# A change to a kernel

A Trainium2 kernel in raw Bass. Each change is traced through the code before it is run; then its result is given, and at the end why.

## The inputs

From the reference program:

~~~python
D_MODEL = 1024
BATCH = 1
SEQ = 512
DEPTH = 2
RMS_EPS = 1e-6
LN_EPS = 1e-5
MIX_WIDTH = D_MODEL
POOL_WIDTH = MIX_WIDTH // 2
POOL_WINDOWS = (2, 4, 8, 16)
POOL_GROUPS = len(POOL_WINDOWS)
POOL_GROUP_DIM = POOL_WIDTH // POOL_GROUPS
SSM_WIDTH = MIX_WIDTH - POOL_WIDTH
SSM_GROUP_DIM = 16
SSM_GROUPS = SSM_WIDTH // SSM_GROUP_DIM
SSM_STATE = 64
DT_MIN = 0.001
DT_MAX = 0.1
CONV_CHANNELS = D_MODEL
CONV_KERNEL = 31
N_EVEN = (DEPTH + 1) // 2
N_ODD = DEPTH // 2
HEAD_DIM = 64
D_FF = 2816
ROPE_THETA = 10000.0
NORM_EPS = 1e-6
NEG_INF = -1e30
A_HEADS = 4
A_VDIM = 2 * HEAD_DIM
A_OUT = A_HEADS * A_VDIM
A_QBLOCK = 128
A_SIZES = (2 * A_HEADS * HEAD_DIM, 2 * A_HEADS * HEAD_DIM, A_OUT)
A_COLS = sum(A_SIZES)
B_HEADS = 8
B_DIM = B_HEADS * HEAD_DIM
B_W_RANK = 64
B_A_RANK = 64
B_G_RANK = 128
B_GN_EPS = 64e-5
B_SIZES = (B_DIM, B_DIM, B_DIM, B_W_RANK, B_A_RANK, B_G_RANK)
B_COLS = sum(B_SIZES)
AB_COLS = A_COLS + B_COLS
C_HEADS = 8
C_KV_GROUPS = 2
CMP_BLOCK = 32
def setup_inputs(seed=0):
    out = dict(first_inputs(seed))
    for name, value in second_inputs(seed + 1).items():
        if name != "x":
            out[name + "_2"] = value
    return out
def setup_inputs(seed=0):
    import zlib
    import numpy as np
    out = dict(_drawn_inputs(seed))
    spreads = {}
    factors = {'ssm_a_re': 64.0,
     'conv_ln_b': 4.896,
     'ffa_norm_2': 4.165,
     'ffb_norm_2': 5.979,
     'diff_subln_2': 21.805,
     'rwkv_a0_2': 3.754,
     'rwkv_kk_2': 5.02,
     'rwkv_ka_2': 2.889,
     'rwkv_lnw_2': 33.538,
     'rwkv_lnb_2': 34.207,
     'nsa_pe_k_2': 64.0,
     'nsa_pe_v_2': 34.576,
     'mlstm_conv_b_2': 64.0,
     'mlstm_ig_b_2': 64.0,
     'mlstm_norm_2': 64.0,
     'final_norm_2': 7.474,
     'ssm_b_re': 2.973,
     'ssm_b_im': 2.998,
     'ssm_c_re': 2.967,
     'ssm_c_im': 2.964,
     'cd_w_in_2': 4.65,
     'cd_w_out_2': 3.624,
     'nsa_w1_k_2': 8.0,
     'nsa_w2_k_2': 8.0,
     'nsa_w1_v_2': 5.131,
     'nsa_w2_v_2': 3.847,
     'mlstm_conv_w_2': 8.0,
     'mlstm_fg_b_2': 8.0}
    for name, (base, spread) in spreads.items():
        noise = np.random.default_rng([zlib.crc32(name.encode()), seed]).standard_normal(out[name].shape)
        drawn = base * np.exp(spread * noise) if base else spread * noise
        out[name] = jnp.asarray(drawn.astype(out[name].dtype))
    for name, factor in factors.items():
        out[name] = (out[name] * factor).astype(out[name].dtype)
    return out
~~~

## The kernel

This version passes the check below. Parts that the changes do not touch are left out, as marked.

~~~python
from contextlib import ExitStack
import math
import numpy as np
import concourse.bass as bass
from concourse import mybir
F32 = mybir.dt.float32
FR = mybir.dt.float32r
I32 = mybir.dt.int32
ACT = mybir.ActivationFunctionType
ALU = mybir.AluOpType
AX = mybir.AxisListType.X
MUL, ADD, SUB, MAX, MIN = ALU.mult, ALU.add, ALU.subtract, ALU.max, ALU.min
P = 128
T = 512
# ... lines 15 to 44 left out
class Count:
    def __init__(self, sem):
        self.sem, self.n, self.value = sem, 0, {}
    def up(self, *names, by=1):
        self.n += by
        for name in names:
            self.value[name] = self.n
        return self.sem, by
# ... lines 53 to 63 left out
class Waits:
    def __init__(self, e, own):
        self.e, self.own, self.met = e, own, {}
    def wait_ge(self, sem, value):
        if value > self.met.get(sem.name, 0):
            self.met[sem.name] = value
            self.e.wait_ge(sem, value)
class Done:
    def then_inc(self, sem, by):
        return self
class Counting:
    def wait_ge(self, sem, value):
        return None
# ... lines 77 to 82 left out
    def activation(self, out, in_, func, bias=0.0, scale=1.0, accum_out=None):
        return Done()
# ... lines 85 to 100 left out
class Pair:
    def __init__(self, hi, lo):
        self.hf, self.h = hi
        self.lf, self.l = lo
    def part(self, f):
# ... lines 106 to 108 left out
class Kernel:
    def __init__(self, nc, io, ctx):
        self.nc, self.io = nc, io
        def sem(name):
            return ctx.enter_context(nc.semaphore(name))
        self.sems = [sem(n) for n in ("tensor_sums", "vector_out", "scalar_out", "gpsimd_out")]
        inputs = ("consts", "consts1", "params", "x0", "x1", "x2", "x3", "ssm_bc", "pool_w", "w2a2", "g2", "nsa_w2")
        moved = ["raw0", "raw1", "shuffle", "out", "lag_zeros", "lags_out", "lags_in"]
        moved += [f"{n}{tl}" for n in ("u_out", "u_in", "y_out", "y_in") for tl in range(4)]
        self.dma_sems = {n: sem(f"{n}_landed") for n in inputs + tuple(moved)}
        self.prm = ctx.enter_context(nc.sbuf_tensor("prm", [P, NCOL], F32))
        self.cst = ctx.enter_context(nc.sbuf_tensor("cst", [P, NCONST], F32))
        self.base = (nc.sbuf_base + 31) // 32 * 32
        self.total = 53215 - NCOL - NCONST - 160
        mem = self.mem = ctx.enter_context(nc.sbuf_tensor("mem", [P, self.total], F32))
        assert nc.sbuf_base == self.base + 4 * self.total
        self.parts = {}
        self.ps = ctx.enter_context(nc.psum_tensor("ps", [P, 8, 512], F32))
        self.u_dram = nc.dram_tensor("u_dram", (4, P, 8, 64), F32, kind="Internal").ap()
        self.y_dram = nc.dram_tensor("y_dram", (8, 16, 32, 64), F32, kind="Internal").ap()
        self.lag_dram = nc.dram_tensor("lag_dram", (32, 16, 256), F32, kind="Internal").ap()
        self.scratch = [nc.dram_tensor(f"scratch{i}", (4, 32, 32, 32), F32, kind="Internal").ap() for i in range(2)]
        self.x = mem[:, 0:4096].rearrange("p (k t) -> p k t", k=8)
        self.hmem = mem[:, 4096:12288]
        self.h = self.pairs(4096, 8192, 8)
        at = 12288
        self.raws = [mem[:, at + i * SLOT:at + (i + 1) * SLOT] for i in range(NR)]
        at += NR * SLOT
        self.wts = [Pair(self.split(at + 2 * i * SLOT, SLOT), self.split(at + (2 * i + 1) * SLOT, SLOT))
                    for i in range(NH)]
        at += 2 * NH * SLOT
        self.nb_at = at
        self.nb = [mem[:, at + i * T:at + (i + 1) * T] for i in range(4)]
        self.sq, self.ss, self.rstd = self.nb[0:2], self.nb[2], self.nb[3]
        self.nb01 = mem[:, at:at + 2 * T]
        at += 4 * T
        self.rT, self.gg = mem[:, at:at + 4], mem[:, at + 8:at + 16]
        self.area = at + 16
        self.weights, self.first = weight_order(io)
        self.even, self.odd, self.hidden, self.ab, self.cd = Even(self), Odd(self), Hidden(self), Ab(self), Cd(self)
        self.restart(Guess)
    def restart(self, kind):
        old = self.counts if kind is Count else None
        self.counts = {}
# ... lines 153 to 156 left out
        self.P, self.V, self.A, self.G = (self.counts[n] for n in "PVAG")
# ... lines 158 to 171 left out
    def cc(self, name, i=0, n=None):
        n = dict(CONSTS)[name] if n is None else n
        return self.cst[:, CC[name] + i:CC[name] + i + n]
    def acc(self, *name):
        return self.ps[:, self.bank.get(name if len(name) > 1 else name[0], 0), :]
# ... lines 177 to 179 left out
    def take(self, w, name, emptied_by, bank=None):
        if bank is None:
            bank = self.cycle[self.at % len(self.cycle)]
            self.at += 1
        if bank in self.held:
            count, last = self.held[bank]
            w.wait_ge(*count[last])
        self.held[bank] = (emptied_by, name)
        self.bank[name] = bank
        return self.ps[:, bank, :]
# ... lines 190 to 193 left out
class Area:
    def __init__(self, K, top=0):
        self.K, self.top = K, top
# ... lines 197 to 207 left out
def weight_order(io):
    out, first = [], {}
    def rows(name, which, n=1024, at=0, i=None, gpsimd=False):
# ... lines 211 to 216 left out
    first[0] = len(out)
# ... lines 218 to 221 left out
    first[1] = len(out)
# ... lines 223 to 227 left out
        first[s] = len(out)
# ... lines 229 to 236 left out
    first[4] = len(out)
# ... lines 238 to 244 left out
    first[7] = len(out)
# ... lines 246 to 260 left out
def mm(e, out, l, r, start, stop):
    return e.matmul(out, l, r, start=start, stop=stop, skip_group_check=True)
# ... lines 263 to 269 left out
def tt(w, out, a, b, op, *names):
    w.wait_ge(*w.own.now)
    w.e.tensor_tensor(out, a, b, op).then_inc(*w.own.up(*names))
# ... lines 273 to 337 left out
        acc = K.take(w, (name, o), emptied_by)
# ... lines 339 to 362 left out
def square_scalar(K, w, s, k, ss, sq, scale=1.0):
# ... lines 364 to 378 left out
    acc = K.take(w, ("ms", s), K.V)
# ... lines 380 to 382 left out
    acc = K.take(w, ("msT", s), K.V)
    for t in range(NT):
        done = mm(w.e, acc[:, t:t + 1], K.ss[:, t * P:(t + 1) * P], K.cc("ones", 0, 1), True, True)
# ... lines 386 to 395 left out
def enter_vector(K, w, s, columns=False):
# ... lines 397 to 401 left out
def enter_scalar(K, w, s, columns=False):
# ... lines 403 to 423 left out
def out_vector(K, w, s, chunks, nxt, gain, factor=None):
# ... lines 425 to 447 left out
NG, NCH, LC = 32, 64, 8
class Even:
    def __init__(self, K):
        m = Area(K)
        at = K.area + m.top
        self.In = m.flat(4096).rearrange("p (g d h) -> p g d h", g=NG, d=LC)
        self.toeplitz = self.In.rearrange("p g d h -> p g (d h)")
        tmp = m.flat(4096)
        self.tmp = tmp.rearrange("p (g d h) -> p g d h", g=NG, d=LC)
        self.InT = tmp.rearrange("p (g n) -> p g n", g=NG)
        self.s5 = tmp[:, 0:2048]
        self.pool_w = tmp[:, 2048:2560]
        self.y2 = K.pairs(at, at + 8 * T, 8)
        self.C = m.flat(9 * 512).rearrange("p (g d h) -> p g d h", g=NG, d=9)
        at = K.area + m.top
        self.cos, self.sin = m.flat(2048), m.flat(2048)
        self.us2 = K.pairs(at, at + 4 * T, 4)
        self.ctmp = K.mem[:, at:at + 2304].rearrange("p (g d h) -> p g d h", g=16, d=9)
        self.us = m.tiles(4)
        self.z = self.us.rearrange("p q t -> p (q t)")
        small = m.flat(1888)
        self.v = [small[:, 32 * i:32 * i + 32] for i in range(24)]
        self.powers = [small[:, 768 + 288 * i:1056 + 288 * i].rearrange("p (d g) -> p d g", d=9) for i in range(2)]
        self.q = [small[:, 1344 + 256 * i:1600 + 256 * i].rearrange("p (d g) -> p d g", d=8) for i in range(2)]
        self.pooled = [small[:, 0:512], small[:, 512:1024]]
        self.gate = small[:, 1024:1536]
        self.turned, self.crossed = small[:, 0:512], small[:, 512:1024]
        self.mag8 = small[:, 1856:1888]
        self.dt, self.mag, self.co, self.si, self.angle, self.turn = self.v[0], self.v[1], self.v[2], self.v[3], \
            self.v[9], self.v[10]
        late = K.cst[:, LATE:NCONST]
        bc = late[:, 0:2048]
        self.bc = bc
        self.b1, self.b2, self.c1, self.c2 = (bc[:, 512 * i:512 * i + 512].rearrange("p (g h) -> p g h", g=NG)
                                              for i in range(4))
        self.u = bc.rearrange("p (g c) -> p g c", g=NG)
        self.ys = bc.rearrange("p (q i c) -> p q i c", q=4, i=LC)
        high = m.tiles(5)
        self.y = [late[:, 2048 + T * i:2048 + T * i + T] for i in range(3)] + [high[:, i, :] for i in range(5)]
        self.lags = K.nb01.rearrange("p (a n) -> p a n", a=8)
    def part(self, a, tl):
# ... lines 489 to 492 left out
    E, e = K.even, w.e
# ... lines 494 to 504 left out
        acc = K.take(w, ("InT", n), K.A)
# ... lines 506 to 514 left out
        done = mm(e, accs[a // 4][32 * q:32 * q + 32, a % 4 * P:a % 4 * P + P],
                  E.In[:, g, 0:2, :].rearrange("p d h -> p (d h)"),
                  E.C[:, g, 0:8, :].rearrange("p d h -> p (d h)"), True, True)
# ... lines 518 to 531 left out
        acc = K.take(w, ("mixed", o), K.V)
# ... lines 533 to 542 left out
    E, e = K.even, w.e
# ... lines 544 to 551 left out
        done = mm(e, crossed[64:128, cols], E.InT[:, g, 0:64], E.u[:, g, :], True, True)
    done.then_inc(*K.P.up(("arrived", tl), ("exchanged", tl)))
def state_out_tensor(K, w, tl):
    E, e = K.even, w.e
    acc = K.take(w, ("s5", tl), K.A)
# ... lines 557 to 561 left out
        done = mm(e, acc[:, 64 * i + 1:64 * i + 64], E.C[:, g, 1:9, :].rearrange("p d h -> p (d h)"),
                  E.z[:, 64 * g:64 * g + 63], False, True)
# ... lines 564 to 580 left out
    E = K.even
# ... lines 582 to 592 left out
    E = K.even
# ... lines 594 to 615 left out
def even_powers(K, w):
    E = K.even
# ... lines 618 to 622 left out
    for n in (1, 2, 4):
        t = tmp[:, 0:32 * n].rearrange("p (d g) -> p d g", d=n)
        ar, ai = b(pr[:, n, :], [P, n, NG], 1), b(pi[:, n, :], [P, n, NG], 1)
# ... lines 626 to 660 left out
    E = K.even
# ... lines 662 to 682 left out
def even_scan(K, w, tl):
    E = K.even
    z, co, si = (E.part(a, tl) for a in (E.z, E.cos, E.sin))
    turned, crossed = E.turned, E.crossed
# ... lines 687 to 698 left out
    E = K.even
    w.wait_ge(*K.P["even_u", o])
    acc, factor = positions(K.acc("even_u", o)), positions(K.rstd)
# ... lines 702 to 704 left out
    E = K.even
# ... lines 706 to 709 left out
    E = K.even
# ... lines 711 to 731 left out
    E = K.even
# ... lines 733 to 788 left out
    E = K.even
# ... lines 790 to 796 left out
    E = K.even
# ... lines 798 to 806 left out
    E, e = K.even, w.e
# ... lines 808 to 874 left out
    E, e = K.even, w.e
# ... lines 876 to 881 left out
    E, e = K.even, w.e
# ... lines 883 to 909 left out
class Odd:
    def __init__(self, K):
        m = Area(K)
        g = m.flat(2 * PADW).rearrange("p (k n) -> p k n", k=2)
        self.g = [g[:, 0, :], g[:, 1, :]]
        self.pads = g[:, :, 0:30]
        self.c = m.tiles(8)
        self.z = m.tiles(8)
        self.vb = [m.tiles(2), m.tiles(2)]
        self.sum = m.flat(T)
        self.prods = [m.flat(T) for _ in range(2)]
        self.mean, self.factor = self.vb[0][:, 0, :], self.vb[0][:, 1, :]
        at = K.area + m.top
        self.y2 = m.pairs(8)
        self.diags = [K.mem[:, at + P * i:at + P * i + P] for i in range(3 * ND)]
    def diag(self, o, k):
        return self.diags[o % 3 * ND + k - NV]
def odd_tensor(K, w):
    E, e = K.odd, w.e
# ... lines 929 to 952 left out
    for k in range(8):
        w.wait_ge(*K.A["deviation", k])
        mm(e, var, K.cc("ones"), K.sq[k % 2], k == 0, k == 7).then_inc(
# ... lines 956 to 960 left out
    E = K.odd
    acc = K.take(w, ("taps", o), K.V)
# ... lines 963 to 965 left out
        done = mm(w.e, acc, E.diag(o, k), E.g[o % 2][:, k:k + T], k == NV, k == 30)
    done.then_inc(*K.P.up(("taps", o)))
def total_tensor(K, w, o):
    w.wait_ge(*K.V["conv", o])
    mm(w.e, K.acc("total"), K.cc("ones"), K.odd.c[:, o, :], o == 0, o == 7).then_inc(
        *K.P.up(*(["total"] if o == 7 else [])))
def conv_vector(K, w, o, first, last):
    E = K.odd
# ... lines 974 to 985 left out
def odd_vector(K, w):
    E = K.odd
    c = K.first[1]
    enter_vector(K, w, 1)
    for o in range(8):
# ... lines 991 to 1002 left out
        if o == 0:
            w.wait_ge(*K.G["pads"])
# ... lines 1005 to 1044 left out
def diags_scalar(K, w, o):
    E = K.odd
    if o > 2:
        w.wait_ge(*K.P["taps", o - 3])
    for k in range(NV, 31):
        w.e.activation(E.diag(o, k), K.cc("ident"), ACT.Copy, scale=K.pc("conv_w", 31 * o + k)).then_inc(*K.A.up())
    K.A.also(("diags", o))
def odd_z_scalar(K, w, o):
    E = K.odd
    w.wait_ge(*K.V["odd_z", o])
    w.e.activation(E.z[:, o, :], E.z[:, o, :], ACT.Silu).then_inc(*K.A.up(("odd_z", o)))
def odd_scalar(K, w):
    E, e = K.odd, w.e
    c = K.first[1]
    w.wait_ge(*K.V["even_y2", 7])
    e.dma_start(K.cst[:, LATE:NCONST], K.io["consts1"]).then_inc(*K.counts["consts1"].up("landed", by=16))
# ... lines 1061 to 1088 left out
    for k in range(9):
        if k < 8:
            w.wait_ge(*K.V["ln", k])
            e.activation(E.c[:, k, :], E.c[:, k, :], ACT.Silu, bias=K.pc("ln_b", k), scale=K.pc("ln_g", k)).then_inc(
                *K.A.up(("ln", k)))
        if k:
            w.wait_ge(*K.V["odd_y", k - 1])
            e.activation(E.y2[k - 1].h, E.c[:, k - 1, :], ACT.Copy).then_inc(*K.A.up(("odd_y2", k - 1)))
# ... lines 1097 to 1102 left out
        square_scalar(K, w, 3, o, K.ss, K.sq, scale=K.pc("final_norm", o))
def odd_gpsimd(K, w):
    E = K.odd
# ... lines 1106 to 1110 left out
class Hidden:
    def __init__(self, K):
        m = Area(K)
        self.hid = m.pairs(FF)
        self.rstd1 = K.mem[:, K.area + m.top - T:K.area + m.top]
# ... lines 1116 to 1119 left out
    up = linear(K, w, ("up", s), FF, 8, K.h, h_ready, K.V)
# ... lines 1121 to 1138 left out
def swiglu_vector(K, w, s, nxt, gain):
# ... lines 1140 to 1144 left out
    for o in range(FF):
# ... lines 1146 to 1148 left out
        if o > 2:
            w.wait_ge(*K.G["hid", s, o - 3])
# ... lines 1151 to 1156 left out
        w.wait_ge(*K.G["factor", s, o])
        tt(w, t, K.acc(("up", s), o), t, MUL, (("up", s), o))
    out_vector(K, w, s, lambda o: c + 2 * FF + 3 * o + 2, nxt, gain, 0.5)
def swiglu_scalar(K, w, s, nxt, gain):
# ... lines 1161 to 1164 left out
    for o in range(FF):
# ... lines 1166 to 1171 left out
        w.e.activation(K.hidden.hid[o].h, t, ACT.Copy).then_inc(*K.A.up(("hid", s, o)))
    out_scalar(K, w, s, lambda o: c + 2 * FF + 3 * o + 2, nxt, gain)
def swiglu_gpsimd(K, w, s, nxt):
    w.wait_ge(*K.A["rstd", ("ms", s)])
    for o in range(FF):
        t = K.nb[o % 3]
        w.wait_ge(*K.A["silu", s, o])
        w.e.tensor_tensor(t, t, K.rstd, MUL).then_inc(*K.G.up(("factor", s, o)))
        w.wait_ge(*K.A["hid", s, o])
        w.e.tensor_tensor(K.hidden.hid[o].l, t, K.hidden.hid[o].hf, SUB).then_inc(*K.G.up(("hid", s, o)))
    out_gpsimd(K, w, s, lambda o: K.first[s] + 2 * FF + 3 * o + 2, nxt)
NC = 16
class Attention:
    def __init__(self, m):
        self.pr = [m.flat(T) for _ in range(8)]
        self.st = [m.flat(4) for _ in range(16)]
        self.pt = [m.flat(T) for _ in range(6)]
def rope_tensor(K, w, name, o, raw, n):
    acc = K.take(w, (name, "turned", o), K.V)
    w.wait_ge(*K.A[name, o])
    mm(w.e, acc[:, 0:n], K.cc("rot"), raw[:, 0:n], True, True).then_inc(*K.P.up((name, "turned", o)))
def rope_scalar(K, w, name, o, raw, n):
    w.wait_ge(*K.P[name, o])
    w.e.activation(raw[:, 0:n], K.acc(name, o)[:, 0:n], ACT.Copy).then_inc(*K.A.up((name, o)))
def rope_vector(K, w, name, o, dst, tmp, n, cos, sin):
    raw, prod = tmp[0][:, 0:n], tmp[1][:, 0:n]
    w.wait_ge(*K.A[name, o])
    tt(w, dst, raw, cos, MUL)
    w.wait_ge(*K.P[name, "turned", o])
# ... lines 1201 to 1203 left out
    acc = K.acc("score", name)
# ... lines 1205 to 1213 left out
def transpose_tensor(K, w, name, pr, n, ready):
    acc = K.take(w, ("pt", name), K.A)
    w.wait_ge(*ready)
    nb = (n + P - 1) // P
    for t in range(nb):
        wd = min(P, n - t * P)
        done = tr(K, w.e, acc[0:wd, t * P:(t + 1) * P], pr[:, t * P:t * P + wd])
    done.then_inc(*K.P.up(("pt", name)))
def transpose_scalar(K, w, name, pt, n):
    rows, cols = (P, n) if n >= P else (n, P)
    w.wait_ge(*K.P["pt", name])
    w.e.activation(pt[0:rows, 0:cols], K.acc("pt", name)[0:rows, 0:cols], ACT.Copy).then_inc(
        *K.A.up(("pt", name)))
class Ab:
    def __init__(self, K):
        m = Area(K)
        self.AR = m.flat(4 * 1024).rearrange("p (a t c s) -> p a t c s", a=4, t=NT, c=2)
        at = K.area + m.top
        self.BK = m.flat(4 * 1024).rearrange("p (a t c s) -> p a t c s", a=4, t=NT, c=2)
        self.N = self.BK.rearrange("p a t c s -> p (a t c s)").rearrange("p (a c k) -> p a c k", a=4, c=NC)
        self.y2b = K.pairs(at, at + 4 * T, 4)
        self.vf = m.tiles(4)
# ... lines 1236 to 1245 left out
        spare = m.flat(1056)
        self.wa = self.g2 = m.flat(T)
        raw = m.flat(2 * (T + 1))
        self.raw = [raw[:, 0:T + 1], raw[:, T + 1:2 * T + 2]]
# ... lines 1250 to 1267 left out
        self.dg = [K.nb[0][:, P * i:P * i + P] for i in range(3)]
        self.rs = K.nb[3]
        self.G = H[:, 0:4096].rearrange("p (a c k) -> p a c k", a=4, c=NC)
# ... lines 1271 to 1277 stand in the diff
    def rk(self, a):
        return self.AR[:, a, :, 1, :]
    def al(self, a):
        return self.AR[:, a, :, 0, :]
# ... lines 1282 to 1285 left out
    def shifted(self, j):
# ... lines 1287 to 1290 left out
        if j < 12:
            return v4(self.vf[:, j - 8, :])
        return v4((self.wa, self.gl)[j - 12])
    def state(self, c):
        return self.N[:, :, 0, :] if c == 1 else self.states[c % 2]
# ... lines 1296 to 1305 stand in the diff
        self.diag = nb[:, 256:512].rearrange("p (c k) -> p c k", c=4)
def v4(a):
    return a.rearrange("p (t s) -> p t s", t=NT)
def ab_low_tensor(K, w, a):
    E, cols = K.ab, slice(a * P, (a + 1) * P)
# ... lines 1311 to 1313 left out
        acc = K.take(w, (name, a), K.A)
        mm(w.e, acc, E.w2[r, cols], E.wa[r, :], True, True).then_inc(*K.P.up((name, a)))
def ab_heads_tensor(K, w, name, source, ready):
    acc = K.take(w, ("ms", name), K.V)
    for a in range(4):
        w.wait_ge(*ready(a))
        done = mm(w.e, acc[0:8, :], K.cc("heads", 8 * a, 8), source(a), a == 0, a == 3)
    done.then_inc(*K.P.up(("ms", name)))
def ab_spread_tensor(K, w, name, a, factors):
    acc = K.take(w, (name, a), K.V)
    w.wait_ge(*K.A["rstd", ("ms", name)])
    mm(w.e, acc, K.cc("rows", P * a, P)[0:8, :], factors[0:8, :], True, True).then_inc(*K.P.up((name, a)))
def ab_bonus_tensor(K, w, a):
    acc = K.take(w, ("bonus", a), K.V)
    w.wait_ge(*K.V["rk", a])
    mm(w.e, v4(acc), K.cc("bones"), K.ab.be(a), True, True).then_inc(*K.P.up(("bonus", a)))
def ab_lower_tensor(K, w, a):
    E = K.ab
    w.wait_ge(*K.V["prepared", a])
    accs = [K.take(w, ("L", a, par), K.V, bank=6 + par) for par in range(2)]
    for t in range(NT):
        for par in range(2):
            r = slice(64 * par, 64 * par + 64)
            done = mm(w.e, accs[par][:, t * P:(t + 1) * P], E.BK[r, a, t, 0, :], E.AR[r, a, t, 0, :], True, True)
    done.then_inc(*K.P.up(("L", a)))
def ab_attention_tensor(K, w):
    E, e = K.ab, w.e
    w.wait_ge(*K.A["av", 3])
    w.wait_ge(*K.V["k", "rope", 3])
    for i in range(20):
# ... lines 1344 to 1352 left out
        if 2 <= i < 18:
# ... lines 1354 to 1356 left out
            w.wait_ge(*K.A["diag", u])
# ... lines 1358 to 1373 left out
def ab_subln_tensor(K, w, hd):
# ... lines 1375 to 1377 left out
    mm(w.e, K.acc("ms", "subln")[0:4, :], K.cc("quarters", 4 * hd, 4), K.ab.sqa[:, hd, :], hd == 0, hd == 3).then_inc(
        *K.P.up(*([("ms", "subln")] if hd == 3 else [])))
def ab_tensor(K, w):
    E, e = K.ab, w.e
# ... lines 1382 to 1384 left out
    for n, _ in enumerate(linear(K, w, "rwkv", 14, 8, K.h, h_ready, K.V)):
# ... lines 1386 to 1395 left out
        if n == 10 or n == 11:
            ab_bonus_tensor(K, w, n - 10)
        if n == 12:
# ... lines 1399 to 1405 stand in the diff
            if o:
# ... lines 1407 to 1418 stand in the diff
    for i in range(18):
        if 1 <= i < 17:
            rwkv_c_tensor(K, w, i - 1)
        if i < 16:
            rwkv_b_tensor(K, w, i)
        if i == 1:
            w.wait_ge(*K.A["rstd", ("ms", "subln")])
            for hd in range(4):
                acc = K.take(w, ("spread", hd), K.V, bank=4 + hd)
                mm(e, acc, K.cst[0:4, CC["sel"] + P * hd:CC["sel"] + P * hd + P], E.rs[0:4, :], True, True).then_inc(
                    *K.P.up(("spread", hd)))
        if 1 <= i < 17:
            rwkv_d_tensor(K, w, i - 1)
# ... lines 1432 to 1439 stand in the diff
            w.wait_ge(*K.V["state", c])
        S = E.state(c)
        if c < NC - 1:
            acc = K.take(w, ("state", c + 1), K.V, bank=4 + c % 2)
            for a in range(4):
                for par in range(2):
                    r = slice(64 * par, 64 * par + 64)
# ... lines 1447 to 1457 left out
    for a in range(4):
        acc = K.take(w, ("mean", a), K.V)
        w.wait_ge(*K.V["yb", a])
        mm(e, acc, K.cc("bones"), E.vf[:, a, :], True, True).then_inc(*K.P.up(("mean", a)))
# ... lines 1462 to 1469 left out
        acc = K.take(w, ("gate", a), K.V)
# ... lines 1471 to 1474 left out
def rwkv_b_tensor(K, w, i):
    E, e = K.ab, w.e
    a, t, z = i // 4, i % 4, E.units[i % 3]
    acc = K.take(w, ("turn", i), K.A, bank=0)
# ... lines 1479 to 1482 left out
    tr(K, e, acc[:, 384:512], z.hat[:, 128:256]).then_inc(*K.P.up(("turn", i)))
    accs = [K.take(w, ("ml", i, par), K.V, bank=1 + par) for par in range(2)]
    for par in range(2):
        r = slice(64 * par, 64 * par + 64)
        mm(e, accs[par][:, 0:256], E.BK[r, a, t, 1, :], E.AR[r, a, t, :, :], True, True)
    for par in range(2):
        r = slice(64 * par, 64 * par + 64)
        done = mm(e, accs[par][:, 256:384], E.BK[r, a, t, 0, :], E.AR[r, a, t, 1, :], True, True)
    done.then_inc(*K.P.up(("ml", i)))
def rwkv_c_tensor(K, w, i):
    z = K.ab.units[i % 3]
    acc = K.take(w, ("rh", i), K.A, bank=3)
    w.wait_ge(*K.V["ml", i, 1])
    w.wait_ge(*K.A["turn", i])
    for par in range(2):
        done = mm(w.e, acc[:, 64 * par:64 * par + 64], z.ml[:, par, 0:128], z.VT[:, 64 * par:64 * par + 64], True,
                  True)
    done.then_inc(*K.P.up(("rh", i)))
def rwkv_d_tensor(K, w, i):
    z = K.ab.units[i % 3]
    acc = K.take(w, ("uw", i), K.A, bank=3)
    w.wait_ge(*K.V["te", i])
    for par in range(2):
        te, cols = z.te[:, par, :, :].rearrange("p c t -> p (c t)"), slice(64 * par, 64 * par + 64)
        at = P + P * par
        mm(w.e, acc[:, at:at + 64], te, z.rh[:, cols], True, True)
        done = mm(w.e, acc[:, at + 64:at + P], te, z.al[:, cols], True, True)
# ... lines 1510 to 1545 stand in the diff
    tt(w, E.al(a), E.al(a), v4(K.acc("kk", a)), MUL, ("kk", a))
    w.wait_ge(*K.A["rates", a])
    tt(w, E.ka(a), E.ka(a), E.be(a), MUL)
    stt(w, E.be(a), E.rk(a), K.pc("rk", a), E.ka(a), MUL, MUL, ("rk", a))
# ... lines 1550 to 1555 left out
    E = K.ab
# ... lines 1557 to 1565 left out
def ab_lower_vector(K, w, a):
    E = K.ab
    w.wait_ge(*K.P["L", a])
    both = K.ps[:, 6:8, :].rearrange("p r (t s) -> p r t s", t=NT)
    for q in range(4):
        rows = slice(32 * q, 32 * q + 32)
        tt(w, E.L[rows, 8 * a:8 * a + 8, :].rearrange("p (r t) s -> p r t s", r=2),
           both[rows, :, :, 32 * q:32 * q + 32],
           K.cc("nstrict", 32 * q, 32)[rows, :].unsqueeze(1).unsqueeze(1).to_broadcast([32, 2, 4, 32]), MUL)
    K.V.also(("L", a), ("L", a, 0), ("L", a, 1))
def ab_inverse_vector(K, w, part):
    E = K.ab
    B, tm = E.blocks, E.tm
    M12 = E.M[:, 0:16, 16:32]
    if part == 0:
        w.wait_ge(*K.counts["shuffle"]["M"])
        memset(w, E.M.rearrange("p s t -> p (s t)")[:, 0:1024:33], 1.0)
        for s in range(14, -1, -1):
            n = 15 - s
            tmv = tm[:, 0:2 * n * n].rearrange("p (b t j) -> p b t j", b=2, t=n)
            tt(w, tmv, B[:, :, s + 1:16, s + 1:16].rearrange("p b j t -> p b t j"),
               b(B[:, :, s, s + 1:16], [P, 2, n, n], 2), MUL)
            reduce(w, B[:, :, s, s + 1:16], tmv, ADD)
    elif part < 5:
        t0, n = 16 - 4 * part, 20 - 4 * part
        tmv = tm[:, 0:64 * n].rearrange("p (s t j) -> p s t j", s=16, t=4)
        tt(w, tmv, b(M12[:, :, 0:n], [P, 16, 4, n], 2),
           b(B[:, 1, 0:n, t0:t0 + 4].rearrange("p j t -> p t j"), [P, 16, 4, n], 1), MUL)
        reduce(w, M12[:, :, t0:t0 + 4], tmv, ADD)
    else:
        s0, n = 4 * part - 20, 36 - 4 * part
        tmv = tm[:, 0:64 * n].rearrange("p (s t j) -> p s t j", s=4, t=16)
        tt(w, tmv, b(B[:, 0, s0:s0 + 4, s0:16], [P, 4, 16, n], 2),
           b(M12[:, s0:16, :].rearrange("p j t -> p t j"), [P, 4, 16, n], 1), MUL)
        reduce(w, M12[:, s0:s0 + 4, :], tmv, ADD, *(["inverse"] if part == 8 else []))
def ab_attention_vector(K, w):
    E = K.ab
    for i in range(17):
# ... lines 1604 to 1611 left out
        if i:
            u = i - 1
            n, st = (u % 4 + 1) * P, E.st[u % 4]
            p0, p1 = E.pr[2 * u % 6], E.pr[(2 * u + 1) % 6]
            w.wait_ge(*K.A["score", u, 1])
# ... lines 1617 to 1624 stand in the diff
        weights_lo(K, w, K.first[4] + n + 3)
        w.wait_ge(*K.P["rwkv", n])
        if n < 2:
            w.wait_ge(*K.G["pads_ab"])
        tt(w, E.raw[n % 2][:, 1:T + 1], K.acc("rwkv", n), K.rstd, MUL, ("rwkv", n))
# ... lines 1630 to 1635 left out
def ab_vector(K, w):
    E = K.ab
    c = K.first[4]
    enter_vector(K, w, 4, columns=True)
# ... lines 1640 to 1664 left out
    stt(w, E.cos, K.cc("cos"), 0.125, K.rstd, MUL, MUL)
    stt(w, E.sin, K.cc("sin"), 0.125, K.rstd, MUL, MUL)
    for o in range(8):
        weights_lo(K, w, c + 14 + o + 3)
        if o:
            ab_rope_vector(K, w, o - 1)
# ... lines 1671 to 1681 stand in the diff
        if o == 5 or o == 6:
            ab_lower_vector(K, w, o - 3)
        if o == 4:
            tt(w, E.cos, K.cc("cos"), K.rstd, MUL)
            tt(w, E.sin, K.cc("sin"), K.rstd, MUL)
# ... lines 1687 to 1692 stand in the diff
        if i < 16:
            rwkv_b_vector(K, w, i)
        if i == 0:
# ... lines 1696 to 1744 left out
    E = K.ab
# ... lines 1746 to 1748 left out
    E = K.ab
    name, o = ("q", n) if n < 4 else ("k", n - 4)
    dst = E.q if n < 4 else E.k
    rope_vector(K, w, name, o, dst[:, o, :], (E.rope[o % 2], E.prod), T, E.cos, E.sin)
def rwkv_b_vector(K, w, i):
    E = K.ab
# ... lines 1755 to 1761 stand in the diff
    if i == 0:
        w.wait_ge(*K.landed("shuffle"))
    u = 8 * a + t
    tt(w, z.te, E.L[:, u:u + 5:4, :].unsqueeze(2).to_broadcast([P, 2, 4, 32]),
       K.cc("cm").unsqueeze(1).unsqueeze(3).to_broadcast([P, 2, 4, 32]), MUL, ("te", i))
    w.wait_ge(*K.P["ml", i])
    tt(w, z.ml, K.ps[:, 1:3, 0:384], b(K.cc("ml"), [P, 2, 384], 1), MUL, ("ml", i, 0), ("ml", i, 1))
# ... lines 1769 to 1779 stand in the diff
        if i < 16:
            n, st = (i % 4 + 1) * P, E.st[i % 4]
            w.wait_ge(*K.V["max", i])
# ... lines 1783 to 1787 left out
        if 1 <= i < 17:
# ... lines 1789 to 1791 left out
            e.activation(E.dg[(i - 1) % 3], K.cc("ident"), ACT.Copy, scale=E.st[(i - 1) % 4][:, 4:5]).then_inc(
                *K.A.up(("diag", i - 1)))
        if 2 <= i < 18:
# ... lines 1795 to 1799 left out
            e.activation(E.pt[u % 2][:, 0:n], K.acc("pt", u)[:, 0:n], ACT.Copy).then_inc(*K.A.up(("pt", u)))
        if i >= 6 and i % 4 == 2:
# ... lines 1802 to 1804 left out
            e.activation(E.ya[:, hd, :], K.acc("ob", hd), ACT.Copy).then_inc(*K.A.up(("ob", hd)))
def ab_rates_scalar(K, w, a):
    E = K.ab
# ... lines 1808 to 1816 left out
    w.e.activation(E.be(a), v4(E.aa[:, a, :]), ACT.Identity, bias=E.ka1[:, a:a + 1], scale=K.pc("ka", a)).then_inc(
        *K.A.up(("rates", a)))
def ab_decays_scalar(K, w, a):
    E, e = K.ab, w.e
    sg, s2, s3 = E.sets[a % 2]
    w.wait_ge(*K.V["sums", a])
    e.activation(s3, s3, ACT.Exp, scale=-DECAY).then_inc(*K.A.up())
    e.activation(sg, s2, ACT.Exp, scale=DECAY).then_inc(*K.A.up())
    w.wait_ge(*K.A.now)
    e.activation(s2, s2, ACT.Exp, scale=-DECAY).then_inc(*K.A.up(("decays", a)))
    w.wait_ge(*K.A.now)
    e.activation(E.PC[:, a, :], s2.rearrange("p (c s) -> p c s", c=NC)[:, :, 31], ACT.Copy).then_inc(
        *K.A.up(("PC", a)))
def ab_rope_scalar(K, w, n):
# ... lines 1831 to 1836 stand in the diff
    c = K.first[4]
    enter_scalar(K, w, 4, columns=True)
    w.wait_ge(*K.P[("x", 3), 7])
    e.dma_start(E.w2, K.io["w2a2"]).then_inc(*K.counts["w2a2"].up("landed", by=16))
    w.wait_ge(*K.V["columns"])
    for n in range(14):
# ... lines 1843 to 1845 left out
        e.activation(E.shifted(j), v4(E.raw[n % 2][:, 1:T + 1]), ACT.Copy, scale=E.mu1[:, j:j + 1]).then_inc(
            *K.A.up(("own", n)))
        if 2 <= n < 6:
            a = n - 2
            w.wait_ge(*K.V["mixed_in", a])
            e.activation(E.al(a), E.ka(a), ACT.Copy, scale=K.pc("kk", a)).then_inc(*K.A.up())
            w.wait_ge(*K.A.now)
            e.activation(E.be(a), E.al(a), ACT.Square).then_inc(*K.A.up(("kk2", a)))
# ... lines 1854 to 1856 left out
        if n == 6:
            w.wait_ge(*K.V["mixed_in", 4])
            e.activation(E.wa[0:64, :], E.wa[0:64, :], ACT.Tanh).then_inc(*K.A.up("wa"))
            w.wait_ge(*K.V["mixed_in", 5])
# ... lines 1861 to 1872 left out
    for o in range(8):
# ... lines 1874 to 1877 left out
        if o == 0:
            w.wait_ge(*K.P["rate", 3])
            e.dma_start(E.g2, K.io["g2"]).then_inc(*K.counts["g2"].up("landed", by=16))
# ... lines 1881 to 1885 left out
    for t in range(4):
        w.wait_ge(*K.P["av", t])
        e.activation(E.vt[:, t, :], K.acc("av", t), ACT.Copy, scale=K.rT[:, t:t + 1]).then_inc(*K.A.up(("av", t)))
    ab_attention_scalar(K, w)
    weights_hi(K, w, c + 28)
    for i in range(18):
        if 1 <= i < 17:
            z = E.units[(i - 1) % 3]
            w.wait_ge(*K.P["rh", i - 1])
# ... lines 1895 to 1901 stand in the diff
            z = E.units[(i - 1) % 3]
            w.wait_ge(*K.P["uw", i - 1])
            e.activation(z.uw, K.acc("uw", i - 1)[:, 128:384], ACT.Copy, scale=-1.0).then_inc(*K.A.up(("uw", i - 1)))
        if i == 1:
            for hd in range(4):
                w.wait_ge(*K.V["spread", hd])
# ... lines 1908 to 1918 stand in the diff
        e.activation(E.sqb[:, a, :], E.vf[:, a, :], ACT.Square).then_inc(*K.A.up(("gn2", a)))
    for o in range(4):
        weights_hi(K, w, c + 26 + o + 4)
# ... lines 1922 to 1924 left out
    for a in range(4):
        w.wait_ge(*K.V["gate", a])
        e.activation(E.y2b[a].h, E.vf[:, a, :], ACT.Copy).then_inc(*K.A.up(("y2b", a)))
# ... lines 1928 to 1934 left out
def ab_gpsimd(K, w):
    E, e = K.ab, w.e
    w.wait_ge(*K.P[("x", 3), 7])
    memset(w, E.pads, 0.0, "pads_ab")
    d1, d2 = K.scratch
    S = K.counts["shuffle"]
# ... lines 1941 to 1946 left out
    e.dma_start(d2.rearrange("c u s t -> (c u) s t"), E.M).then_inc(*S.up("d2", by=16))
    w.wait_ge(*S["d2"])
    for q in range(4):
        e.dma_start(E.L[32 * q:32 * q + 32, :, :], d2[q].rearrange("u s t -> s u t")).then_inc(
            *S.up("landed", by=16))
    w.wait_ge(*K.P[("ms", "subln")])
    for i in range(16):
        a, t, z = i // 4, i % 4, E.units[i % 3]
        if i == 0:
# ... lines 1956 to 1962 stand in the diff
class Cd:
    def __init__(self, K):
        m = Area(K)
        self.y = m.tiles(8)
        keep = m.top
        self.rope = [(self.y[:, 4, :], K.nb[0]), (self.y[:, 5, :], K.nb[1])]
        self.cos, self.sin = self.y[:, 6, :], self.y[:, 7, :]
        self.q = m.tiles(4)
        self.kk = m.tiles(2)
        self.vt = m.flat(NT * 280).rearrange("p (t c) -> p t c", t=NT)
        self.KCX = m.flat(1024).rearrange("p (j n) -> p j n", j=16)
        self.VCX = m.flat(1024).rearrange("p (j n) -> p j n", j=16)
        self.CX = m.pairs(2, 1024)
        self.hidn = m.flat(4 * 62).rearrange("p (a n) -> p a n", a=4)
        self.kcm = m.flat(31)
        self.vcm = m.flat(128)
        self.w2 = m.flat(4 * 64).rearrange("p (a n) -> p a n", a=4)
        self.pb = m.flat(4)
        self.at = Attention(m)
        self.gt = m.flat(NT * 24).rearrange("p (t c) -> p t c", t=NT)
        m.top = keep
        high = K.area + m.top
        self.qk = m.tiles(4)
        self.dv = m.tiles(4)
        raw = m.flat(2 * (T + 3)).rearrange("p (k n) -> p k n", k=2)
        self.raw = [raw[:, 0, :], raw[:, 1, :]]
        self.pads = raw[:, :, 0:3]
        self.s1, self.s2, self.s3 = m.flat(T), m.flat(T), m.flat(T)
        self.og = m.tiles(4)
        rows = m.tiles(4)
        self.Fr = rows[:, 0, :]
        self.F0, self.G0, self.C0 = rows[0:4, 1, :], rows[0:4, 2, :], rows[0:4, 3, :]
        self.cT = m.flat(16)
        self.y2 = K.pairs(high, K.area + m.top, 8)
        self.es = [m.flat(T) for _ in range(4)]
        self.gm = [(m.flat(T), m.flat(T)) for _ in range(2)]
# ... lines 1999 to 2003 left out
    E, e = K.cd, w.e
# ... lines 2005 to 2026 left out
    acc = K.take(w, ("kcm", 0), K.A)
# ... lines 2028 to 2032 left out
    acc = K.take(w, "vcm", K.A)
# ... lines 2034 to 2052 left out
    acc = K.take(w, "F0", K.V)
# ... lines 2054 to 2056 left out
    acc = K.take(w, "cT", K.V)
    w.wait_ge(*K.V["C0"])
    for t in range(NT):
        done = tr(K, e, acc[:, 4 * t:4 * t + 4], E.C0[:, t * P:(t + 1) * P])
# ... lines 2061 to 2064 left out
    E = K.cd
# ... lines 2066 to 2076 left out
    E, e, at = K.cd, w.e, K.cd.at
# ... lines 2078 to 2106 left out
def mlstm_tensor(K, w):
    E, e = K.cd, w.e
# ... lines 2109 to 2111 left out
    for i in range(20):
# ... lines 2113 to 2123 left out
        if 2 <= i < 18:
# ... lines 2125 to 2131 left out
            mm(e, ad[:, s * P:T], K.cc("ones"), e1[:, s * P:T], s == 0, s == 3).then_inc(
                *K.P.up(("e1", i - 2), *([("an", hd), ("ad", hd)] if s == 3 else [])))
        if i >= 7 and i % 4 == 3:
# ... lines 2135 to 2137 left out
            mm(e, acc, K.cc("ones"), E.s2, True, True).then_inc(*K.P.up(("ms", ("od", hd))))
    K.ring(0, 1, 2, 3, 4, 5, 6, 7)
def nsa_vector(K, w):
    E, at = K.cd, K.cd.at
# ... lines 2142 to 2159 left out
def cd_vector(K, w):
    E = K.cd
    c = K.first[7]
    enter_vector(K, w, 7, columns=True)
    tt(w, E.cos, K.cc("cos"), K.rstd, MUL)
    tt(w, E.sin, K.cc("sin"), K.rstd, MUL)
    turned = K.rstd.rearrange("p (n s) -> p s n", s=16)
# ... lines 2167 to 2194 left out
    for o in range(4):
# ... lines 2196 to 2198 left out
        if o < 2:
            w.wait_ge(*K.G["pads_cd"])
# ... lines 2201 to 2239 left out
    E = K.cd
# ... lines 2241 to 2244 left out
def mlstm_vector(K, w):
    E = K.cd
    a_, b_ = E.s1, E.s2
    for i in range(20):
        if i < 16:
            hd, s = i // 4, i % 4
            e1 = E.es[i % 4][:, s * P:T]
            w.wait_ge(*K.A["G", "head", hd])
# ... lines 2253 to 2277 left out
    E, at, e = K.cd, K.cd.at, w.e
# ... lines 2279 to 2296 left out
def oc_scalar(K, w, hd):
    w.wait_ge(*K.P["oc", hd])
    w.e.activation(K.cd.y[:, hd, :], K.acc("oc", hd), ACT.Copy).then_inc(*K.A.up(("oc", hd)))
def cd_scalar(K, w):
    E, e = K.cd, w.e
# ... lines 2302 to 2305 left out
    enter_scalar(K, w, 7, columns=True)
    for o in range(4):
        weights_hi(K, w, c + o + 3)
    w.wait_ge(*K.G["pe_cols"])
    for kv, z in enumerate((E.KCX, E.VCX)):
        w.wait_ge(*K.V["blocks", 2 * kv + 1])
        e.activation(E.CX[kv].h, z.rearrange("p j n -> p (j n)"), ACT.Copy).then_inc(*K.A.up(("CX", kv)))
# ... lines 2313 to 2353 left out
    act(w, s2, s2, ACT.Exp, scale=-1.0)
# ... lines 2355 to 2359 left out
    E = K.cd
# ... lines 2361 to 2366 left out
    E, e = K.cd, w.e
# ... lines 2368 to 2394 left out
    E = K.cd
# ... lines 2396 to 2475 left out
        K = Kernel(nc, io, ctx)
# ... lines 2477 to 2485 left out
def _constants():
# ... lines 2487 to 2495 left out
    R = np.zeros((P, P), f)
# ... lines 2497 to 2521 left out
    cm = i[:, None] // 32 == np.arange(4)[None, :]
# ... lines 2523 to 2530 left out
    heads = np.zeros((4, P, 8), f)
# ... lines 2532 to 2622 left out
def kernel(**inputs):
# ... lines 2624 to 2627 left out
    io = {k: nc.dram_tensor(f"in_{k}", a.shape, F32, kind="ExternalInput").ap() for k, a in arrays.items()}
    io["out"] = nc.dram_tensor("out_0", (P, 8, T), F32, kind="ExternalOutput").ap()
# ... lines 2630 to 2633 left out
~~~

## The check

Each version is built for the chip and then run in the instruction-level simulator with its race detector on. The run must end, and the outputs must be finite and agree with the reference within bounds. A version can fail by a data race, a semaphore race, a deadlock, NaN or inf, wrong values, a read of memory that it has not written, or a refusal by the build. The simulator fills memory that was never written with NaN and refuses most reads of bytes that still belong to an earlier tile.

## Change 1, to the kernel above

~~~diff
--- before.py
+++ after.py
@@ -1271,7 +1271,8 @@
         high = H[:, 4096:8192]
         vt = K.mem[:, at + 8 * T:at + 12 * T]
         nb = K.mem[:, K.nb_at:K.nb_at + 3 * T]
-        self.units = [AbSet(high[:, 768 * i:768 * i + 768], high[:, 2304 + T * i:2304 + T * i + T],
+        masked = [spare[:, 0:1024], raw[:, 0:1024], high[:, 3072:4096]]
+        self.units = [AbSet(high[:, 768 * i:768 * i + 768], high[:, 2304 + 256 * i:2560 + 256 * i], masked[i],
                             vt[:, 640 * i:640 * i + 640], nb[:, T * i:T * i + T]) for i in range(3)]
         self.states = [high[:, 256 * i:256 * i + 256].rearrange("p (a v) -> p a v", a=4) for i in range(2)]
         self.sqb = vt.rearrange("p (k n) -> p k n", k=4)
@@ -1296,10 +1297,12 @@
     def scores(self, K, i):
         return K.ps[:, 2 * (i % 2):2 * (i % 2) + 2, :]
 class AbSet:
-    def __init__(self, ml, turned, wide, nb):
+    def __init__(self, ml, turned, masked, wide, nb):
         self.ml = ml.rearrange("p (r c) -> p r c", r=2)
         self.turned = turned
-        self.al, self.VT, self.hatB, self.hatK = (turned[:, P * i:P * i + P] for i in range(4))
+        self.al, self.VT = (turned[:, P * i:P * i + P] for i in range(2))
+        self.masked = masked.rearrange("p (c j) -> p c j", c=4)
+        self.BX, self.KX = (self.masked[:, :, P * j:P * j + P] for j in range(2))
         self.te = wide[:, 0:256].rearrange("p (r c t) -> p r c t", r=2, c=4)
         self.uw, self.rh = wide[:, 256:512], wide[:, 512:640]
         self.hat = nb[:, 0:256]
@@ -1399,7 +1402,6 @@
             ab_low_tensor(K, w, 2)
         if n == 13:
             ab_low_tensor(K, w, 3)
-            ab_lower_tensor(K, w, 0)
     for first, name in ((0, "q"), (4, "k")):
         for o, _ in enumerate(linear(K, w, name, 4, 8, K.h, h_ready, K.A)):
             n = first + o
@@ -1407,12 +1409,12 @@
                 rope_tensor(K, w, name, o - 1, E.rope[(o - 1) % 2], T)
             elif n:
                 rope_tensor(K, w, "q", 3, E.rope[1], T)
-            if n == 0:
-                ab_lower_tensor(K, w, 1)
+            if n < 2:
+                ab_lower_tensor(K, w, n)
             if n == 1 or n == 2:
                 ab_bonus_tensor(K, w, n + 1)
-            if n == 4 or n == 5:
-                ab_lower_tensor(K, w, n - 2)
+            if n == 4 or n == 6:
+                ab_lower_tensor(K, w, n // 2)
     rope_tensor(K, w, "k", 3, E.rope[1], T)
     linear_tok(K, w, "av", T, K.h, h_ready, K.A)
     ab_attention_tensor(K, w)
@@ -1432,8 +1434,8 @@
         if i >= 2:
             rwkv_e_tensor(K, w, i - 2)
     yb = [K.take(w, ("yb", a), K.V, bank=a) for a in range(4)]
-    w.wait_ge(*K.V["R", 15])
-    w.wait_ge(*K.A["vf", 15])
+    w.wait_ge(*K.V["ar", 15])
+    w.wait_ge(*K.A["N", 15])
     for c in range(1, NC):
         t, cs = c // 4, 32 * (c % 4)
         if c > 1:
@@ -1510,36 +1512,28 @@
     done.then_inc(*K.P.up(("uw", i)))
 def rwkv_e_tensor(K, w, i):
     e, z = w.e, K.ab.units[i % 3]
-    first = K.take(w, ("R", i), K.V, bank=4)
-    for c in range(1, 4):
-        K.take(w, ("G", i, c), K.V, bank=4 + c)
-    if i:
-        w.wait_ge(*K.A["vf", i - 1])
+    accG = K.take(w, ("G", i), K.V, bank=4)
+    accN = K.take(w, ("N", i), K.A, bank=5)
+    accR = K.take(w, ("R", i), K.A, bank=6)
     w.wait_ge(*K.A["uw", i])
-    for kind in range(3):
-        for c in range(4):
-            rows = slice(32 * c, 32 * c + 32)
-            for par in range(2):
-                r = slice(64 * par, 64 * par + 64)
-                u, wt = z.uw[rows, P * par:P * par + 64], z.uw[rows, P * par + 64:P * par + P]
-                out = K.ps[r, 4 + c, :]
-                if kind == 0:
-                    mm(e, out[:, 0:64], wt, z.hatB[rows, r], True, True)
-                elif kind == 1:
-                    mm(e, out[:, 64:128], z.hatB[rows, r], u, True, False)
-                else:
-                    mm(e, out[:, 64:128], z.hatK[rows, r], z.VT[rows, r], False, True)
-    for kind in range(3):
-        for par in range(2):
-            r = slice(64 * par, 64 * par + 64)
-            u, wt = z.uw[:, P * par:P * par + 64], z.uw[:, P * par + 64:P * par + P]
-            if kind == 0:
-                mm(e, first[r, 256:384], wt, z.ml[:, par, 256:384], True, True)
-            elif kind == 1:
-                mm(e, first[r, 384:512], z.VT[:, r], z.ml[:, par, 128:256], True, False)
-            else:
-                done = mm(e, first[r, 384:512], u, z.ml[:, par, 256:384], False, True)
+    heads = [(slice(64 * par, 64 * par + 64), z.uw[:, P * par:P * par + 64], z.uw[:, P * par + 64:P * par + P],
+              z.ml[:, par, :]) for par in range(2)]
+    for r, u, wt, ml in heads:
+        done = mm(e, accG[r, 0:256].rearrange("p (c k) -> p c k", c=4), wt, z.BX[:, :, r], True, True)
+    done.then_inc(*K.P.up(("G", i)))
+    for r, u, wt, ml in heads:
+        mm(e, accR[r, 0:128], wt, ml[:, 256:384], True, True)
+    for r, u, wt, ml in heads:
+        mm(e, accR[r, 128:256], z.VT[:, r], ml[:, 128:256], True, False)
+    for r, u, wt, ml in heads:
+        done = mm(e, accR[r, 128:256], u, ml[:, 256:384], False, True)
     done.then_inc(*K.P.up(("R", i)))
+    for c in range(4):
+        for r, u, wt, ml in heads:
+            mm(e, accN[r, 64 * c:64 * c + 64], z.BX[:, c, r], u, True, False)
+        for r, u, wt, ml in heads:
+            done = mm(e, accN[r, 64 * c:64 * c + 64], z.KX[:, c, r], z.VT[:, r], False, True)
+    done.then_inc(*K.P.up(("N", i)))
 def ab_kk_vector(K, w, a):
     E = K.ab
     w.wait_ge(*K.P["kk", a])
@@ -1617,8 +1611,8 @@
             recip(w, st[:, 4:6], st[:, 2:4])
             stt(w, st[:, 6:7], st[:, 5:6], E.lam[:, 5:6], st[:, 2:3], MUL, MUL, ("ratio", u))
             stt(w, p0[:, 0:n], p1[:, 0:n], st[:, 6:7], p0[:, 0:n], MUL, ADD, ("mixed_pr", u))
-        if i < 9:
-            ab_inverse_vector(K, w, i)
+        if i < 6:
+            ab_inverse_vector(K, w, 3 + i)
 def ab_project_vector(K, w, n):
     E = K.ab
     if n < 14:
@@ -1671,11 +1665,11 @@
         if o == 0:
             ab_sums_vector(K, w, 2)
             ab_kk_vector(K, w, 3)
-            ab_lower_vector(K, w, 0)
         if o == 1:
             ab_sums_vector(K, w, 3)
+            ab_lower_vector(K, w, 0)
+        if o == 2:
             ab_lower_vector(K, w, 1)
-        if o == 2:
             ab_decayed_vector(K, w, 2)
         if o == 3:
             ab_decayed_vector(K, w, 3)
@@ -1687,6 +1681,8 @@
     weights_lo(K, w, c + 25)
     ab_rope_vector(K, w, 7)
     weights_lo(K, w, c + 26)
+    for part in range(3):
+        ab_inverse_vector(K, w, part)
     ab_attention_vector(K, w)
     weights_lo(K, w, c + 28)
     for i in range(18):
@@ -1755,7 +1751,7 @@
     a, t, z = i // 4, i % 4, E.units[i % 3]
     pcs = E.PC[:, a, 4 * t:4 * t + 4]
     if i > 2:
-        w.wait_ge(*K.P["R", i - 3])
+        w.wait_ge(*K.P["N", i - 3])
     tt(w, z.hat.rearrange("p (j c s) -> p j c s", j=2, c=4),
        E.BK[:, a, t, :, :].rearrange("p j (c s) -> p j c s", c=4), pcs.unsqueeze(1).unsqueeze(3).to_broadcast(
            [P, 2, 4, 32]), MUL, ("hat", i))
@@ -1769,11 +1765,12 @@
 def rwkv_e_vector(K, w, i):
     E = K.ab
     a, t, z = i // 4, i % 4, E.units[i % 3]
+    w.wait_ge(*K.P["G", i])
+    w.wait_ge(*K.G["diag", i])
+    tt(w, E.G[:, a, 4 * t:4 * t + 4, :], K.acc("G", i)[:, 0:256].rearrange("p (c k) -> p c k", c=4), z.diag, ADD,
+       ("G", i))
     w.wait_ge(*K.P["R", i])
-    w.wait_ge(*K.G["diag", i])
-    tt(w, E.G[:, a, 4 * t:4 * t + 4, :], K.ps[:, 4:8, 0:64], z.diag, ADD)
-    tt(w, E.AR[:, a, t, 1, :], E.AR[:, a, t, 1, :], K.ps[:, 4, 256:384], ADD, ("R", i), ("G", i, 1), ("G", i, 2),
-       ("G", i, 3))
+    tt(w, E.AR[:, a, t, 1, :], E.AR[:, a, t, 1, :], K.acc("R", i)[:, 0:128], ADD, ("ar", i))
 def ab_attention_scalar(K, w):
     E, e = K.ab, w.e
     for i in range(20):
@@ -1831,6 +1828,8 @@
     name, o = ("q", n) if n < 4 else ("k", n - 4)
     if n > 1:
         w.wait_ge(*K.V["q" if n < 6 else "k", "rope", (n - 2) % 4])
+    else:
+        w.wait_ge(*K.V["mixed_in", 12 + n])
     rope_scalar(K, w, name, o, K.ab.rope[o % 2], T)
 def ab_scalar(K, w):
     E, e = K.ab, w.e
@@ -1895,7 +1894,15 @@
             e.activation(z.rh, K.acc("rh", i - 1)[:, 0:128], ACT.Copy).then_inc(*K.A.up(("rh", i - 1)))
         if i < 16:
             w.wait_ge(*K.P["turn", i])
-            e.activation(E.units[i % 3].turned, K.acc("turn", i), ACT.Copy).then_inc(*K.A.up(("turn", i)))
+            z, acc = E.units[i % 3], K.acc("turn", i)
+            if i > 2:
+                w.wait_ge(*K.P["N", i - 3])
+            e.activation(z.turned, acc[:, 0:256], ACT.Copy).then_inc(*K.A.up())
+            if i == 0:
+                w.wait_ge(*K.counts["shuffle"]["d2"])
+            for k in range(4):
+                e.activation(z.masked[:, k, :], acc[:, 256:512], ACT.Copy, scale=K.cc("cm", k, 1)).then_inc(
+                    *K.A.up(("turn", i)))
         if i == 0:
             rstd_scalar(K, w, ("ms", "subln"), E.rs[0:4, :])
         if 1 <= i < 17:
@@ -1908,11 +1915,13 @@
                 e.activation(E.y2a[hd].h, E.ya[:, hd, :], ACT.Copy).then_inc(*K.A.up(("y2a", hd)))
         if i >= 2:
             a, t = (i - 2) // 4, (i - 2) % 4
-            w.wait_ge(*K.V["R", i - 2])
-            e.activation(E.N[:, a, 4 * t:4 * t + 4, :], K.ps[:, 4:8, 64:128], ACT.Copy).then_inc(
+            w.wait_ge(*K.V["ar", i - 2])
+            e.activation(E.vf[:, a, t * P:(t + 1) * P], K.acc("R", i - 2)[:, 128:256], ACT.Copy).then_inc(
+                *K.A.up(("R", i - 2)))
+            w.wait_ge(*K.P["N", i - 2])
+            e.activation(E.N[:, a, 4 * t:4 * t + 4, :],
+                         K.acc("N", i - 2)[:, 0:256].rearrange("p (c k) -> p c k", c=4), ACT.Copy).then_inc(
                 *K.A.up(("N", i - 2)))
-            e.activation(E.vf[:, a, t * P:(t + 1) * P], K.ps[:, 4, 384:512], ACT.Copy).then_inc(
-                *K.A.up(("vf", i - 2)))
     weights_hi(K, w, c + 29)
     for a in range(4):
         w.wait_ge(*K.V["centred_y", a])
@@ -1956,7 +1965,7 @@
             for k in range(4):
                 w.wait_ge(*K.A["PC", k])
         if i > 2:
-            w.wait_ge(*K.V["R", i - 3])
+            w.wait_ge(*K.V["G", i - 3])
         tt(w, z.diag, b(K.cc("ident64"), [P, 4, 64], 1), b(E.PC[:, a, 4 * t:4 * t + 4], [P, 4, 64], 2), MUL,
            ("diag", i))
     out_gpsimd(K, w, 4, lambda o: K.first[4] + 34 + o, 5)
~~~

### Trace

1. Hunks in order.
 - `masked`: three 1024-column buffers in `spare`, `raw` and `high[3072:4096]`; `turned` shrinks to 256 columns.
 - `AbSet`: `BX`, `KX` replace `hatB`, `hatK`.
 - Tensor: `ab_lower_tensor` 0 to 3 now at n = 0, 1, 4, 6 (banks 6, 7).
 - State phase waits on V `ar` 15 and A `N` 15.
 - `rwkv_e_tensor`: G, N, R in banks 4, 5, 6.
 - Vector: inverse parts 0 to 2 before attention, 3 to 8 inside; lower 0 and 1 at o = 1, 2; hat waits P `N`; `rwkv_e_vector` split.
 - Scalar: new `mixed_in` wait for rope; masked copies; R and N evacuations.
 - GpSimd: diag waits V `G`.

2. SBUF ranges in `high` (4096 columns). `ml` covers 0:2304, `turned` covers 2304:2560, 2560:2816 and 2816:3072, and masked[2] covers 3072:4096. They are disjoint. `spare` has 1056 columns and `raw` has 1026, so 1024 fits in both.

3. Who else owns `spare`? Its declaration is 1056 = 2 × 528, matching 16x16 diagonal blocks of a 32-wide matrix. The aliases are in left-out lines. The first masked[0] write sits behind `w.wait_ge(*K.counts["shuffle"]["d2"])`, which is full only after the store of `E.M` landed. GpSimd itself waits `S["d2"]` before issuing the four later loads, so the count d2 can be met only by the earlier DMAs. The Trainium skill's DMA page requires the full count and warns of overlapping DMAs on one semaphore; here the later ones start only past that count. If `tm` is in `raw`, the same wait covers it, since the M store follows the inverse.

4. Lower order, tensor against vector. Tensor n=0: linear q0, lower(0). n=1: linear q1, rope turn 0, lower(1), whose take waits V `L` 0. Vector o=1: rope 0 needs turn 0, already ahead of lower(1) on tensor; then sums 3 and lower 0. No cycle. Middle: tensor n=6 issues turn k1, then lower(3), waiting V `L` 2 from o=5, where rope 4 needs turn k0 issued at n=5. Vector o=6 then reads L 3. No cycle either.

5. Moved wait: lower(1) at n=0 held P behind V `L` 0 by its take, and scalar rope copy 1 inherited that. The added waits on `mixed_in` 12 and 13 name the last readers of `raw[0]` and `raw[1]`. They precede the rope writes on Scalar, so a rope buffer laid over `raw` is protected. These names belong to projection indices 0 to 13, whose production precedes the q loop in vector order as far as printed.

6. Inverse parts 0 to 2 move ahead of attention. M requires L 3, made at o=6, before this point. Part 0 waits for shuffle M. `ab_rope_vector(7)` waited for P turn k3, so rope reads are complete. Could `tm` lie over `h`, still read by `linear_tok`? The declaration of `tm` is left out; nothing printed places it there. Parts 3+i for i=0..5 give 3..8, and 8 still carries `inverse`.

7. Masked copy. Bank 0 columns 256:512 hold hatB and hatK, transposed. For k = 0..3 the scale is `cc("cm", k, 1)`, 1 on tokens 32k..32k+31. The view is [128,4,256]; `BX` is columns 0:128, `KX` 128:256. Name `("turn", i)` is raised four times and `up` keeps the last value, so waiters see all copies. The unit-reuse wait is `P["N", i-3]`, the last matmul group of that unit.

8. G matmul: stationary `wt` [128,64], moving `z.BX[:, :, r]` [128,4,64], output [64,4,64] = 256 columns in one bank. The sum over 128 tokens with others zeroed equals the former 32-row product. N: for c, `BX` with `u`, then `KX` with `VT`, the same operands as before. Columns 64c:64c+64 fit 256.

9. PSUM bits. The Trainium skill's PSUM page says a first matmul clears bits over the bank and the written quadrants. In N, head 0 and head 1 are in different quadrants; both start, both accumulate, then c+1 starts, when c is finished. In R, the 0:128 part is finished before the 128:256 starts; the two starts are in different quadrants and each is followed by one accumulation. No open group is cleared.

10. Bank ownership. G: V reads, raising `("G", i)`, which the next take awaits. R: V reads 0:128 and raises `ar`; Scalar waits `ar`, reads 128:256 and raises `R`; the next take waits A `R`, so both reads are past and never together. N: only Scalar. Trip i=0: banks 4, 5, 6 were held by spread 0, 1, 2, emptied by V, and the takes wait. Bank 7's holder remains recorded for the next user.

11. Progress. Middle trip i=5: tensor runs c(4), b(5), d(4), e(3); e(3) waits A `N` 2, raised in Scalar trip 4. Scalar trip 4 needs P `N` 2 from tensor trip 4 and V `ar` 2, which needs P `G` and `R` 2. No cycle. Scalar turn 5 waits P `N` 2, already issued. Last trip: i=17 handles unit 15.

12. N aliases BK: the (a,t) slice is 256 columns in both. Its readers, `ml` matmuls and `hat`, precede P `N` i. `vf` is written after P `R` i, after the V transpose.

13. State phase. `ar` 15 follows G 15 on V; A `N` 15 follows R 15 on A, so G, AR, N and `vf` are all covered. State bank 5 waits A `N` 15, bank 4 waits V `G` 15. GpSimd diag reuse waits V `G` i-3, the only reader of diag.

14. Weighing. Sums, banks, waits and loops all close on printed lines. The riskiest new access is the write to masked[0] and masked[1] over `spare` and `raw`, closed by the wait for `d2`; the early inverse parts depend on an unseen location of `tm`, a residual risk of a race. The forecast is a pass.

Verdict before the run: it passes the check (chance of passing: 77 in 100).

### Result

The version passed the check. It also gave the right result on a Trainium2 chip.

## Why change 1 passed

A near version failed with a data race:

~~~text
RaceCondition: Single-core race (core 0)
WRITE(mem) without proper synchronization with prior op READ(mem) that updates shuffle_landed to 96, but this WRITE only waited on shuffle_landed >= 80. The prior op is SDMA packets on SWDGE queue 0 (qPoolDynamic) engines 0,1,2,3,4,5,6,7,8,9,10,11,12,13,14,15 (#22 on engine 0).
Prior Instruction I-23029 :  PL DMACopy wait:S[vector_out]>=1081 out=[dt.float32@scratch1_set:[[1024, 128], [1, 1024]]] in=[dt.float32@mem_set+44624:[[48012, 128], [1, 1024]]] queue=qPoolDynamic mode=Copy oob_is_err=True cce_op=AluOpType.bypass single_packet=False ant_dge_precooked=False  update:S[shuffle_landed]+=16
[cut]
~~~

From that version to this one:

~~~diff
--- before.py
+++ after.py
@@ -1899,4 +1899,6 @@
                 w.wait_ge(*K.P["N", i - 3])
             e.activation(z.turned, acc[:, 0:256], ACT.Copy).then_inc(*K.A.up())
+            if i == 0:
+                w.wait_ge(*K.counts["shuffle"]["d2"])
             for k in range(4):
                 e.activation(z.masked[:, k, :], acc[:, 256:512], ACT.Copy, scale=K.cc("cm", k, 1)).then_inc(
~~~

The weak place is the reuse of `E.M`'s memory. `masked = [spare[:, 0:1024], raw[:, 0:1024], high[:, 3072:4096]]` gives ScalarE new buffers, and its copies into `z.masked` start at i = 0. GpSimd's `e.dma_start(d2.rearrange("c u s t -> (c u) s t"), E.M)` still has to read 1024 columns of `mem`.

The near version lacks the i = 0 wait. Its message names that store: a read of `mem` into `scratch1`, raising `shuffle_landed` to 96, while the unnamed write had waited only for 80. The writer is likely a ScalarE masked copy, since the added wait stands directly before those copies and is the only difference. The 80 likely comes from the earlier shuffle count that `ab_inverse_vector` waits for.

`w.wait_ge(*K.counts["shuffle"]["d2"])` asks for 96. GpSimd waits for the same count before it issues the next four loads, so they cannot fill the 96 early. ScalarE's later masked copies stand behind that wait on the same queue.

The rule is in the message and in the Trainium skill's DMA page: only the full increment shows that a DMA has finished. The kernel before the change put the turned data in `high` and had no masked buffers over `spare` or `raw`. This version passed the simulator and, in a separate run, the chip.

The trace in hindsight. The forecast was right. Step 3 decided it: it found the wait for `d2` before the first masked write and tested whether later loads could meet the count early. Step 6 rested on the unseen place of `tm`, step 3 partly on unseen aliases of `spare`, and step 5 on the unseen production of `mixed_in`. The pass and the near message settle that the store's source needs the wait; the pass in the simulator leaves no reported race from the early inverse parts. The bank and loop recounts of steps 4, 8, 10 and 11 hold against the printed code, except for a label in step 10: its "Trip i=0" is unit 0, which `rwkv_e_tensor` handles in loop trip 2, after the `spread` takes of trip 1.

To carry over. When a change lays new compute buffers over memory that a DMA still reads, check that the first writer is ordered after that DMA has finished, for instance by a wait for its full count, its own or one of another engine that it follows, and that no later DMA on the same semaphore can supply part of that count.
